# A change to a kernel

A Trainium2 kernel in Tile. Each change is traced through the code before it is run; then its result is given, and at the end why.

## The inputs

From the reference program:

~~~python
D_MODEL = 1024
BATCH = 1
SEQ = 256
DEPTH = 2
HEAD_DIM = 64
MOBA_HEADS = D_MODEL // (2 * HEAD_DIM)
MOBA_BLOCK = 256
MOBA_TOPK = 3
NSA_HEADS = D_MODEL // (2 * HEAD_DIM)
NSA_KV_GROUPS = 2
NSA_HEADS_PER_GROUP = NSA_HEADS // NSA_KV_GROUPS
NSA_CMP_BLOCK = 32
NSA_CMP_STRIDE = 16
NSA_CMP_HIDDEN = 256
NSA_SLC_BLOCK = 64
NSA_TOPN = 16
NSA_WINDOW = 512
NSA_FORCE_SCORE = 1e6
FOX_HEADS = D_MODEL // HEAD_DIM
D_FF = 4 * D_MODEL
REL_BUCKETS = 32
REL_MAX_DISTANCE = 1024
QUERY_BLOCK = 128
SEQ_ALIGN = MOBA_BLOCK
RMS_EPS = 1e-5
NEG_INF = -1e30
MOBA_W = MOBA_HEADS * HEAD_DIM
NSA_W = NSA_HEADS * HEAD_DIM
NSA_KV_W = NSA_KV_GROUPS * HEAD_DIM
EVEN_SPLITS = (MOBA_W, MOBA_W, MOBA_W, NSA_W) + (NSA_KV_W,) * 6 + (3 * NSA_HEADS,)
EVEN_IN = sum(EVEN_SPLITS)
FOX_W = FOX_HEADS * HEAD_DIM
ODD_SPLITS = (FOX_W, FOX_W, FOX_W, FOX_HEADS)
ODD_IN = sum(ODD_SPLITS)
N_BIAS_HEADS = MOBA_HEADS + NSA_HEADS
DEPTH_2 = 1
ATTN_HEADS = 8
ATTN_QK_DIM = 32
Q_BLOCK = 128
def setup_inputs(seed=0):
    out = dict(first_inputs(seed))
    for name, value in second_inputs(seed + 1).items():
        if name != "x":
            out[name + "_2"] = value
    return out
def setup_inputs(seed=0):
    import zlib
    import numpy as np
    out = dict(_drawn_inputs(seed))
    spreads = {}
    factors = {'mix_norm': 3.726,
     'cmp_pos_k': 7.781,
     'lambda_q1_2': 8.0,
     'lambda_k1_2': 8.0,
     'lambda_q2_2': 3.782,
     'lambda_k2_2': 34.928,
     'attn_subln_g_2': 2.985,
     'conv_b_2': 3.722,
     'ffn2_post_g_2': 3.587}
    for name, (base, spread) in spreads.items():
        noise = np.random.default_rng([zlib.crc32(name.encode()), seed]).standard_normal(out[name].shape)
        drawn = base * np.exp(spread * noise) if base else spread * noise
        out[name] = __import__('jax').numpy.asarray(drawn.astype(out[name].dtype))
    for name, factor in factors.items():
        out[name] = (out[name] * factor).astype(out[name].dtype)
    return out
~~~

## The kernel

This version passes the check below. Parts that the changes do not touch are left out, as marked.

~~~python
import math
from contextlib import ExitStack
import numpy as np
import concourse.bass as bass
import concourse.tile as tile
from concourse import mybir
F32 = mybir.dt.float32
F32R = mybir.dt.float32r
AF = mybir.ActivationFunctionType
OP = mybir.AluOpType
AX = mybir.AxisListType
BIG = 1e30
HUGE = 3e38
RAW, RING = 3, 3
LATES = 3, 4, 4, 2
LAG_T, LAG_V = 2, 3
STOP = None
class Chunk:
    __slots__ = ("ap", "n", "split", "spare", "raw", "hi", "lo", "at", "done", "ring", "both")
    def __init__(self, ap, n, split, spare):
        self.ap, self.n, self.split, self.spare = ap, n, split, spare
        self.raw = self.hi = self.lo = None
        self.at = 0
        self.done = False
class Stream:
    def __init__(self, K, chunks):
        self.K = K
        self.c = chunks
        self.split = [c for c in chunks if c.split]
        self.ring = [c for c in self.split if not c.spare]
        for i, c in enumerate(self.ring):
            c.ring = i
        self.loaded = self.prepped = self.used = 0
    def load(self, most=99):
        K = self.K
        while self.loaded < len(self.c) and most > 0:
            j = self.loaded
            if j >= RAW:
                o = self.c[j - RAW]
                if not (o.at == o.n if o.split else o.done):
                    return
            c = self.c[j]
# ... lines 43 to 46 left out
    def piece(self):
# ... lines 48 to 50 left out
        c = self.split[j]
        if c.raw is None or (not c.spare and c.ring >= RING and not self.ring[c.ring - RING].done):
            return False
        K, nc = self.K, self.K.nc
# ... lines 55 to 70 left out
        c.at = b
# ... lines 72 to 75 left out
    def pump(self, n=1):
        self.load()
        while n > 0 and self.piece():
            n -= 1
    def next(self):
        c = self.c[self.used]
        self.used += 1
        self.load()
        while c.split and c.at < c.n:
            assert self.piece(), self.used
        assert c.raw is not None
        return c
    def free(self, c):
        c.done = True
class Kern:
    def __init__(self, ctx, tc, A):
        self.tc, self.nc, self.A = tc, tc.nc, A
        self.sb = ctx.enter_context(tc.tile_pool(name="sb", bufs=1))
        self.ps = ctx.enter_context(tc.tile_pool(name="ps", bufs=1, space=bass.MemoryType.PSUM))
        self.late_turn = None
        self.deferred = []
    def t(self, shape, name, bufs=1, dt=F32):
        tl = self.sb.tile(shape, dt, name=name, tag=name, bufs=bufs)
        return tl
    def soon(self, n):
        return self.tc.high_priority(offset=n)
    def later(self, inst, than):
        self.tc.add_manual_dep(getattr(inst, "ins", inst), getattr(than, "ins", than).name, mybir.DependencyInfo(
            mybir.DependencyClass.NoSync, mybir.DependencyReason.DATA), reason="order")
    def bank(self, tag="b"):
        tl = self.ps.tile([128, 512], F32, name="ps_" + tag, tag="ps_" + tag, bufs={"b": 4, "p": 2}[tag])
        return tl
    def opair(self):
        tl = self.ps.tile([128, 2, 512], F32, name="ps_o", tag="ps_o", bufs=1)
        return tl
    def load_bc(self, tl, ap, n, eng=None):
        return (eng or self.nc.gpsimd).dma_start(
            tl, bass.AP(tensor=ap.tensor, offset=ap.offset, ap=[[0, 128], [1, n]]))
    def gain(self, name, idx=None, eng=None):
        g = self.t([128, 1024], "gain", 2)
        ap = self.A[name]
        ap = ap if idx is None else ap[idx]
        self.load_bc(g, ap, 1024, eng)
        return g
    def plan(self):
        A = self.A
        L = []
        def add(name, idx, n=2048, split=True, spare=False):
            L.append(Chunk(A[name][idx], n, split, spare))
# ... lines 125 to 137 left out
        def mlp(a, b, n, late):
# ... lines 139 to 142 left out
            for g in range(n):
                while rest and rest[0][2] == g:
                    name, idx, _ = rest.pop(0)
                    add(name, idx + (g,))
# ... lines 147 to 169 left out
    def mm(self, out, l, r, start, stop):
        self.last_mm = self.nc.tensor.matmul(out, l, r, start=start, stop=stop)
    def mmo(self, out, l, r, start):
        self.nc.tensor.matmul(out, l, r, start=start, stop=False, skip_group_check=True)
    def projB(self, c, f, ps, xx, w=256, quantum=4, one=True):
        m = min(w, 128)
        hi = c.hi[:, :8 * w].rearrange("p (k n) -> p k n", k=8)
        lo = c.lo[:, :8 * w].rearrange("p (k n) -> p k n", k=8)
        s = slice(f * m, f * m + m)
        for k in range(8):
            xh, xl = xx[:, k, :256], xx[:, k, 256:]
            if one:
                self.mm(ps[:m, :256], hi[:, k, s], xh, k == 0, False)
                self.mm(ps[:m, :256], hi[:, k, s], xl, False, False)
            else:
                self.mm(ps[:m], hi[:, k, s], xx[:, k, :], k == 0, False)
            self.mm(ps[:m, :256], lo[:, k, s], xh, False, k == 7)
            if k % quantum == quantum - 1:
                yield
    def addB(self, ps, dst):
        nc = self.nc
        m = dst.shape[0]
        tmp = self.t([128, 256], "tB", 2)
        nc.scalar.activation(tmp[:m], ps[:m, 256:512], AF.Copy)
        nc.vector.tensor_add(dst, ps[:m, :256], tmp[:m])
    def copyB(self, ps, dst, scale=1.0):
        self.nc.scalar.activation(dst, ps[:dst.shape[0], :256], AF.Copy, scale=scale)
    def chunkB(self, xx, evac):
        ws = self.ws
        c = ws.next()
        for f in range(2):
            ps = self.bank("p")
            for i, _ in enumerate(self.projB(c, f, ps, xx)):
                if i:
                    self.flush()
                    evac(f, ps)
                    if f:
                        ws.free(c)
                ws.pump()
                yield
    def smallB(self, xx, evac):
        c = self.ws.next()
        ps = self.bank("p")
        for k in range(8):
            xh, xl = xx[:, k, :256], xx[:, k, 256:]
            if k:
                self.mm(ps[:16, :256], c.hi[:, k], xl, False, False)
            self.mm(ps[:32, :256], c.both[:, k], xh, k == 0, k == 7)
            if not k:
                self.mm(ps[:16, :256], c.hi[:, k], xl, False, False)
        self.ws.free(c)
        z = self.t([128, 256], "tB", 2)
        self.copyB(ps, z[:32])
        def out():
            p2 = self.bank("p")
            for t in range(2):
                self.mm(p2[:, t * 16:t * 16 + 16], z[:32, t * 128:t * 128 + 128], self.add16[:32], True, True)
            evac(p2[:, :32].rearrange("p (t n) -> p t n", t=2))
        self.deferred.append(out)
    def projA(self, c, out, xx, k0, nk, n, start, stop, T=(0, 1)):
        hi = c.hi[:, :nk * n].rearrange("p (k n) -> p k n", k=nk)
        lo = c.lo[:, :nk * n].rearrange("p (k n) -> p k n", k=nk)
        for k in range(nk):
            for t in T:
                xh = xx[:, k0 + k, t * 128:t * 128 + 128]
                xl = xx[:, k0 + k, 256 + t * 128:256 + t * 128 + 128]
                self.mm(out[t], xh, hi[:, k], start and k == 0, False)
                self.mm(out[t], xh, lo[:, k], False, False)
                self.mm(out[t], xl, hi[:, k], False, stop and k == nk - 1)
            yield
    def chunkA(self, xx, n, evac):
        ws = self.ws
        ps = [self.bank("p") for _ in range(2)]
        for j in range(2):
            c = ws.next()
            for i, _ in enumerate(self.projA(c, [p[:, :n] for p in ps], xx, 4 * j, 4, n, j == 0, j == 1)):
                if i == 3:
                    ws.free(c)
                    if j:
                        for t in range(2):
                            evac(t, ps[t])
                ws.pump()
                yield
    def begin(self, xx, items):
        ws = self.ws
        todo = []
        o = self.opair()
        for n, evac in items:
            todo.append((n, evac, [ws.next() for _ in range(1 + (n > 256))]))
        after = []
        for t in range(2):
            if t:
                self.late_turn()
            for i, (n, evac, cs) in enumerate(todo):
                ps = (o[:, i] if not t and i < 2 else self.bank())[:, :n]
                for j, c in enumerate(cs):
                    nk = 8 // len(cs)
                    for i2, _ in enumerate(self.projA(c, {t: ps}, xx, nk * j, nk, n, j == 0, j + 1 == len(cs), (t,))):
                        if i2 % 4 == 3:
                            yield
                    if t:
                        ws.free(c)
                    ws.pump(2)
                f = evac(t, ps)
                if t:
                    self.flush()
                    if after[i]:
                        after[i]()
                    if f:
                        self.deferred.append(f)
                else:
                    after.append(f)
    def flush(self):
        while self.deferred:
            self.deferred.pop(0)()
    def feature_major(self, evac, func=AF.Copy, tag="b"):
        z = []
        def ev(t, ps):
            z.append(self.t([128, 384], "P", 5)[:, :256])
            self.nc.scalar.activation(z[t], ps, func)
            return out if t else None
        def out():
            for f in range(2):
                b = self.bank(tag)
                for i in range(2):
                    self.nc.tensor.transpose(b[:, i * 128:i * 128 + 128], z[i][:, f * 128:f * 128 + 128], self.ident)
                evac(f, b)
        return 256, ev
    def down(self, c, acc, hx, k0, start, stop, T=(0, 1)):
        hi = c.hi.rearrange("p (k n) -> p k n", k=2)
        lo = c.lo.rearrange("p (k n) -> p k n", k=2)
        for t in T:
            for h in range(2):
                s = slice(h * 512, h * 512 + 512)
                for k in range(2):
                    xh = hx[:, k0 + k, t * 128:t * 128 + 128]
                    xl = hx[:, k0 + k, 256 + t * 128:256 + t * 128 + 128]
                    self.mm(acc[t][h], xh, hi[:, k, s], start and k == 0, False)
                    self.mm(acc[t][h], xh, lo[:, k, s], False, False)
                    self.mm(acc[t][h], xl, hi[:, k, s], False, stop and k == 1)
                yield
    def split(self, hi, lo, src):
        self.nc.scalar.activation(hi, src, AF.Copy)
        self.nc.vector.tensor_sub(lo, src, hi)
    def turn(self, src, xx, k0, t, n=4, tag="b"):
        w = min(n, 4)
        for b in range(0, n, w):
            ps = self.bank(tag)
            for k in range(w):
                self.nc.tensor.transpose(ps[:, k * 128:k * 128 + 128],
                                         src[:, (b + k) * 128:(b + k) * 128 + 128], self.ident)
            s = slice(k0 + b, k0 + b + w)
            self.split(xx[:, s, t * 128:t * 128 + 128], xx[:, s, 256 + t * 128:256 + t * 128 + 128],
                       ps[:, :w * 128].rearrange("p (k n) -> p k n", k=w))
    def rstd(self, halves, junk, eps):
        nc = self.nc
        ss = self.t([128, 2], "ss", 4)
        for h in range(2):
            nc.scalar.activation(junk[:, h * 512:h * 512 + 512], halves[h], AF.Square, scale=1.0 / 32,
                                 accum_out=ss[:, h:h + 1])
        m = self.t([128, 1], "ms", 4)
        nc.vector.scalar_tensor_tensor(m, ss[:, 0:1], eps, ss[:, 1:2], op0=OP.add, op1=OP.add)
        r = self.t([128, 1], "rs", 4)
        self.last_pow = nc.gpsimd.tensor_tensor(r, m, self.mhalf, op=OP.pow)
        return r
    def scaled(self, dst, src, r, G):
        self.nc.vector.scalar_tensor_tensor(dst, src, r, G, op0=OP.mult, op1=OP.mult)
    H = (slice(0, 512), slice(512, 1024))
    def prenorm(self, t, G, eps):
        x = self.x[:, t, :]
        xn = self.t([128, 1024], "xn", 2)
        r = self.rstd([x[:, s] for s in self.H], xn, eps)
        for s in self.H:
            self.scaled(xn[:, s], x[:, s], r, G[:, s])
        return xn
    def attend(self, jobs):
        nc = self.nc
        flight, pend, todo = [], [], list(jobs)
        while todo or flight or pend:
# ... lines 349 to 352 left out
            J = at.get(LAG_T)
            if J:
                b = self.bank()
                P = J["P"][0]
# ... lines 357 to 363 left out
            J = at.get(LAG_V)
# ... lines 365 to 374 left out
            J = at.get(1)
            if J and "post" in J:
                J["post"](J)
            if todo and todo[0]["ready"]():
                J = todo.pop(0)
                J["age"] = 0
                flight.append(J)
                st = []
                for q, k in J["qk"]:
                    b = self.bank()
                    self.mm(b[:, 0:128], q[:, 0:128], k[:, 0:128], True, True)
                    self.mm(b[:, 128:384], q[:, 128:256], k[:, 0:256], True, True)
                    st.append(b)
                nm = self.t([128, 4], "nm", 4)
                J["P"] = []
                T0, T1, s0 = J["T"]()
                for m, b in enumerate(st):
                    s = s0 if s0 is not None else self.t([128, 384], "S", 3)
                    P = self.t([128, 384], "P", 5)
                    for j, (o, w, T) in enumerate(((0, 128, T0), (128, 256, T1))):
                        a = 2 * m + j
                        nc.vector.tensor_tensor_reduce(
# ... lines 397 to 404 left out
    def once(self, fn):
        box = []
        def get():
            if not box:
                box.append(fn())
            return box[0]
        return get
    def drive(self, main, side):
        alive = True
        for hold in main:
            if alive and not hold:
                alive = next(side, StopIteration) is not StopIteration
        if alive:
            for _ in side:
                self.ws.pump()
    def setup(self):
# ... lines 421 to 443 left out
        self.rowm = c[:, 1024:1026]
        self.heads = c[:, 1026:1034]
        self.add30 = c[:, 1034:1064]
        self.add16 = c[:, 1064:1080]
# ... lines 448 to 451 left out
        ps = self.bank()
# ... lines 453 to 464 left out
    def back(self, ap):
        step, n = ap.ap[-1]
        return bass.AP(tensor=ap.tensor, offset=ap.offset + step * (n - 1), ap=list(ap.ap[:-1]) + [[-step, n]])
    def start_norm(self, eps):
        xx = self.xx = self.t([128, 8, 512], "xx", 2, F32R)
        a = self.prenorm(0, self.G0, eps)
        self.ws.pump(1)
        self.turn(a, xx, 0, 0, 8)
        b = self.prenorm(1, self.G0, eps)
        self.ws.pump(1)
        def late():
            with self.soon(300):
                self.turn(b, xx, 0, 1, 8, "p")
        self.late_turn = late
    def even(self):
        nc, A, ws, xx = self.nc, self.A, self.ws, self.xx
        F = set()
# ... lines 482 to 492 left out
        kcv = vs[:, 1536:2048].rearrange("p (j n) -> p j n", j=2)
        gate = self.t([128, 2, 24], "gate")
        w2 = self.t([128, 416], "par")
        w2k = w2[:, :256].rearrange("p (a b n) -> p a b n", a=2, b=2)
# ... lines 497 to 502 left out
        T = self.T
        E = {}
        def B(dst, scale=1.0):
            return self.chunkB(xx, lambda f, ps: self.copyB(ps, dst[:, f], scale))
        def cmp_moves():
            lo, hi = slice(0, 64), slice(64, 128)
            nc.scalar.dma_start(c2[lo, :, 1, :], kcv[hi])
            nc.scalar.dma_start(c2[hi, :, 0, 0:255], kcv[lo, :, 1:256])
            self.later(nc.gpsimd.tensor_copy(c2[lo, :, 0, :], kcv[lo]), self.rel_load)
            self.later(nc.gpsimd.tensor_copy(c2[hi, :, 1, 0:255], kcv[hi, :, 1:256]), self.rel_load)
        def cmp_blocks(j):
            for g in range(2):
                src = c2[:, j, g, :].rearrange("p (n l) -> p l n", l=16)
                for h in range(2):
                    nc.vector.tensor_tensor(
                        blk[:, j, 8 * h:8 * h + 8, g, :], src[:, 0:16:2, h:h + 15],
                        pos[:, j, 8 * h:8 * h + 8, None].to_broadcast([128, 8, 15]), op=OP.add)
            bs = self.t([128, 1024], "gain", 2, F32R)[:, :960].rearrange("p (l a n) -> p l a n", l=16, a=2)
            self.split(bs[:, :, 0], bs[:, :, 1], blk[:, j].rearrange("p l g n -> p l (g n)"))
            return bs
        def cmp_first(j, bs):
            ps = self.bank("p")
            o, o2 = ps[:30, :256], ps[:60, :256]
            for b in range(2):
                c = ws.next()
                hi = c.hi.rearrange("p (l n) -> p l n", l=8)
                lo = c.lo.rearrange("p (l n) -> p l n", l=8)
                for l in range(8):
                    i = 8 * b + l
                    if i:
                        self.mm(o, bs[:, i, 0], lo[:, l], False, False)
                    self.mm(o2, bs[:, i].rearrange("p a n -> p (a n)"), hi[:, l], i == 0, i == 15)
                    if not i:
                        self.mm(o, bs[:, i, 0], lo[:, l], False, False)
                    if l == 7:
# ... lines 538 to 541 left out
            h = E["h%d" % j] = self.t([128, 256], "tB", 2)
            nc.vector.tensor_copy(h[:60], o2)
        def cmp_act(j):
            h = E["h%d" % j]
# ... lines 546 to 562 left out
        def cmp_second(j, hcm):
# ... lines 564 to 570 left out
            else:
                for ct in range(2):
                    self.mm(ps[:120, :64], hcm[:, ct], w2v[:, ct], ct == 0, ct == 1)
                nc.vector.tensor_tensor(vb[:120].rearrange("p (h d) -> p h d", h=8),
                                        ps[:120, None, :64].to_broadcast([120, 8, 64]),
                                        self.heads[:120, :, None].to_broadcast([120, 8, 64]), op=OP.mult)
        def cmp_softmax():
            cb = cbs[:, :240].rearrange("p (t h n) -> p t h n", t=2, h=8)
# ... lines 579 to 595 left out
        def cmp_weights(s):
            sm = self.t([128, 2, 8], "csm")
            nc.vector.tensor_reduce(sm, s, axis=AX.X, op=OP.add)
            nc.vector.reciprocal(sm, sm)
            nc.vector.tensor_mul(sm, sm, gate[:, :, 0:24:3])
            nc.vector.tensor_mul(sm, sm, self.rowm[:, :, None].to_broadcast([128, 2, 8]))
            nc.vector.tensor_mul(s, s, sm[:, :, :, None].to_broadcast([128, 2, 8, 15]))
        cpt = []
        def cmp_turn(s):
            for t in range(2):
                pt = w2[:, 128 * t:128 * t + 128]
                ps = self.bank("p")
                nc.tensor.transpose(ps[:120, :128], s[:, t].rearrange("p h n -> p (h n)"), self.ident)
                nc.scalar.activation(pt[:120], ps[:120, :128], AF.Copy)
                cpt.append(pt)
        def main():
            def ev(t, ps):
                nc.scalar.activation(gate[:, t], ps[:, 256:280], AF.Exp, scale=-1.0)
                nc.scalar.activation(nv[:, t], ps[:, :256], AF.Copy)
            yield from self.begin(xx, [(280, ev)])
            nc.vector.tensor_scalar(gate, gate, 1.0, None, op0=OP.add)
            nc.vector.reciprocal(gate, gate)
            for dst, src in ((pos, "pos"), (w2k[:, :, 0, :], "w_k2"), (w2k[:, :, 1, :], "w_k2"), (w2v, "w_v2")):
                self.later(nc.gpsimd.dma_start(dst, A[src]), self.rel_load)
            for i in range(2):
                yield from B(nq[:, 2 * i:2 * i + 2], -0.125)
            yield from B(kk)
            F.add("nv")
            yield from B(kcv)
            cmp_moves()
            yield from B(mq[:, 0:2], -0.125)
            b0, b1 = cmp_blocks(0), cmp_blocks(1)
            yield from cmp_first(0, b0)
            mkB = B(mk[:, 0:2])
            next(mkB)
# ... lines 631 to 634 left out
            cmp_second(0, hk)
            yield from mkB
            F.add("m0")
            s = cmp_softmax()
            yield
            yield from cmp_first(1, b1)
            cmp_weights(s)
            vA = self.chunkA(xx, 512, lambda t, ps: nc.scalar.activation(mv[:, t], ps, AF.Copy))
            hv = None
            for i, _ in enumerate(vA):
                yield
            hv = cmp_act(1)
# ... lines 647 to 651 left out
            cmp_turn(s)
            yield from mqB
            mkB = B(mk[:, 2:4])
            next(mkB)
            yield
            while "nO1" not in F:
                yield
            nsa_sum()
            yield from mkB
            F.add("m1")
            yield from self.early_out(F, "nsa", oT, (4, 6))
        oT = self.oT = self.t([128, 8, 512], "xx", 2, F32R)
        nO = [self.once(self.opair) for _ in range(2)]
        mO = self.once(self.opair)
        no = [self.t([128, 1024], "xn", 2) for _ in range(2)]
        nsum = self.t([128, 2, 8, 2], "nsum")
        nsa = [[], []]
        msum = self.t([128, 8, 2], "msum")
        jobs = []
        def nsa_out(b):
            def f(pend):
                r = self.t([128, 8, 2], "mr")
                nc.vector.reciprocal(r, nsum[:, b])
                for t in range(2):
                    nc.vector.tensor_mul(r[:, :, t], r[:, :, t], gate[:, t, b + 1:24:3])
                    o = no[t][:, 512 * b:512 * b + 512]
                    nc.vector.tensor_tensor(o.rearrange("p (h d) -> p h d", h=8),
                                            nO[b]()[:, t, :].rearrange("p (h d) -> p h d", h=8),
                                            r[:, :, t, None].to_broadcast([128, 8, 64]), op=OP.mult)
                F.add("nO%d" % b)
            return f
        def nsa_sum():
            for t in range(2):
                o = no[t]
                nc.gpsimd.tensor_tensor(o[:, :512], o[:, :512], o[:, 512:], op=OP.add)
                ps = self.bank("p")
                self.mm(ps, cpt[t][:120, :], vb[:120, :], True, True)
                nc.vector.tensor_add(o[:, :512], o[:, :512], ps)
                self.turn(o, oT, 4, t)
            F.add("nsa")
        def moba_out(pend):
            r = self.t([128, 8, 2], "mr")
            nc.vector.reciprocal(r, msum)
            for t in range(2):
                o = self.t([128, 1024], "xn", 2)
                nc.vector.tensor_tensor(o[:, :512].rearrange("p (h d) -> p h d", h=8),
                                        mO()[:, t, :].rearrange("p (h d) -> p h d", h=8),
                                        r[:, :, t, None].to_broadcast([128, 8, 64]), op=OP.mult)
                self.pre_out.append(lambda o=o, t=t: self.turn(o, oT, 0, t))
        for h in range(8):
            g = h // 4
            s = slice(g * 64, g * 64 + 64)
            Th = (self.back(T[:, 8 + h, 0:128]), self.back(T[:, 8 + h, 0:256]), None)
            for b in range(2):
                nsa[b].append(dict(
                    ready=lambda: "nv" in F, qk=[(nq[s, h % 4], kk[s, b])], T=lambda Th=Th: Th,
                    v=[nv[:, t, b * 128 + g * 64:b * 128 + g * 64 + 64] for t in range(2)],
                    O=nO[b], col=h * 64, first=h == 0, sum=nsum[:, b, h], ev="av"[h % 2]))
        jobs += nsa[0] + nsa[1]
        for b in range(2):
            nsa[b][-1]["after"] = lambda pend, b=b: pend.append(nsa_out(b))
        for h in range(8):
            s = slice(h % 2 * 64, h % 2 * 64 + 64)
            Th = (self.back(T[:, h, 0:128]), self.back(T[:, h, 0:256]), None)
            need = ("mv", "m%d" % (h // 4))
            jobs.append(dict(
                ready=lambda need=need: all(n in F for n in need), qk=[(mq[s, h // 2], mk[s, h // 2])],
                T=lambda Th=Th: Th, v=[mv[:, t, h * 64:h * 64 + 64] for t in range(2)], O=mO, col=h * 64,
                first=h == 0, sum=msum[:, h], ev="av"[h % 2]))
        jobs[-1]["after"] = lambda pend: pend.append(moba_out)
        self.pre_out = []
        self.drive(main(), self.attend(jobs))
    def early_out(self, F, flag, oT, ks):
        while flag not in F:
            yield
        ws = self.ws
        self.acc0 = [self.bank("p") for _ in range(2)]
        self.early = [(ws.next(), k) for k in ks]
        self.early_src = oT
        for i, (c, k) in enumerate(self.early):
            for _ in self.down(c, {0: self.acc0}, oT, k, i == 0, False, (0,)):
                ws.pump()
                yield
    def late_out(self, rest, epi, nlate=2):
        ws = self.ws
        acc = {0: self.acc0, 1: [self.bank() for _ in range(2)]}
        def run(c, src, k, start, stop, t):
            for _ in self.down(c, acc, src, k, start, stop, (t,)):
                pass
        for i, (c, k) in enumerate(self.early):
            run(c, self.early_src, k, i == 0, False, 1)
            ws.free(c)
# ... lines 744 to 755 left out
        def part(t):
            for c, src, k in late:
                run(c, src, k, False, k == rest[-1][1] and src is rest[-1][0], t)
                if t:
                    ws.free(c)
        self.finish(part, acc, epi, "p")
    def finish(self, part, acc, epi, tag):
# ... lines 763 to 767 left out
        part(1)
        if a is not None:
            xx = self.xx = self.t([128, 8, 512], "xx", 2, F32R)
            with self.soon(300):
# ... lines 772 to 775 left out
        def late():
            with self.soon(300):
                self.turn(b, xx, 0, 1, 8, "p")
        self.late_turn = late
    def add_x(self, t, acc):
        for s, a in zip(self.H, acc):
            x = self.x[:, t, s]
            self.nc.vector.tensor_add(x, x, a)
    def add_epi(self, G, eps):
        def epi(t, acc):
            self.add_x(t, acc)
            return self.prenorm(t, G, eps)
        return epi
    def final_epi(self, Gf, epsf, G, eps):
        def epi(t, acc):
            self.add_x(t, acc)
            x = self.x[:, t, :]
            xn = self.t([128, 1024], "xn", 2)
            r = self.rstd([x[:, s] for s in self.H], xn, epsf)
            for s in self.H:
                self.scaled(x[:, s], x[:, s], r, Gf[:, s])
            return self.prenorm(t, G, eps)
        return epi
    def post_epi(self, f, Gp, G, eps, out=None):
        def epi(t, acc):
            nc = self.nc
            xn = self.t([128, 1024], "xn", 2)
            r = self.rstd(acc, xn, eps)
            for s, a in zip(self.H, acc):
                x = self.x[:, t, s]
                self.scaled(xn[:, s], a, r, Gp[:, s])
                if f == 1.0:
                    nc.vector.tensor_add(x, x, xn[:, s])
                else:
                    nc.vector.scalar_tensor_tensor(x, xn[:, s], f, x, op0=OP.mult, op1=OP.add)
                if out is not None:
                    nc.sync.dma_start(out[t * 128:t * 128 + 128, s], x)
            if out is not None:
                return None
            return self.prenorm(t, G, eps)
        return epi
    def mlp(self, n, gated, late, epi):
        nc, ws, xx = self.nc, self.ws, self.xx
        self.mark = self.last_pow
        HX = [self.t([128, 3120], nm, 1, F32R)[:, :3072].rearrange("p (s a n) -> p s a n", s=3, a=2)
              for nm in ("q12", "k12")]
        sg = {}
        def hidden(g):
            return HX[g % 2][:, g // 2 % 3]
        def gate(f, ps):
            s = sg[f] = self.t([128, 384], "S", 3)[:, :256]
            self.addB(ps, s)
            nc.scalar.activation(s, s, AF.Silu)
        def up(g, f, ps):
            h = self.t([128, 384], "P", 5)[:, :256]
            if gated:
                self.addB(ps, h)
                nc.vector.tensor_mul(h, sg[f], h)
            else:
                s = self.t([128, 384], "S", 3)[:, :256]
                self.addB(ps, s)
                nc.vector.scalar_tensor_tensor(h, s, 0.0, s, op0=OP.max, op1=OP.mult)
            H = hidden(g)
            self.split(H[:, f, 0:256], H[:, f, 256:512], h)
        def chunk(evac):
            c = ws.next()
            for f in range(2):
                ps = self.bank()
                for _ in self.projB(c, f, ps, xx, one=False):
                    pass
                self.flush()
                if f:
                    ws.free(c)
                evac(f, ps)
                ws.pump(2)
        def square(g):
            def ev(t, ps):
                s = self.t([128, 384], "S", 3)[:, :256]
                h = self.t([128, 384], "P", 5)[:, :256]
                nc.scalar.activation(s, ps, AF.Relu)
                nc.vector.tensor_mul(h, s, s)
                return lambda: self.turn(h, hidden(g), 0, t, 2, "b" if t and g == 2 else "p")
            return 256, ev
        def gate0(t, ps):
            sg[t] = self.t([128, 384], "S", 3)[:, :256]
            nc.scalar.activation(sg[t], ps, AF.Silu)
        def up0(t, ps):
            h = self.t([128, 384], "P", 5)[:, :256]
            nc.vector.tensor_mul(h, ps, sg[t])
            return lambda: self.turn(h, hidden(0), 0, t, 2, "p")
        def gate1(f, ps):
            sg[f] = self.t([128, 384], "S", 3)[:, :256]
            nc.scalar.activation(sg[f], ps[:, :256], AF.Copy)
# ... lines 869 to 872 left out
        for _ in self.begin(xx, items):
# ... lines 874 to 876 left out
        for g in range(n):
            if gated and g > 1:
                chunk(gate)
            if g > (0 if gated else 2):
                chunk(lambda f, ps: up(g, f, ps))
            if 1 <= g < n - late + 1:
                c = ws.next()
# ... lines 884 to 888 left out
        def part(t):
            for i, c in enumerate(cs):
                for _ in self.down(c, acc, hidden(n - late + i), 0, False, i == late - 1, (t,)):
                    pass
                if t:
                    ws.free(c)
                ws.pump(2)
# ... lines 896 to 911 left out
    def fox(self):
        nc, A, ws, xx = self.nc, self.A, self.ws, self.xx
        F = set()
# ... lines 915 to 917 left out
        CB = self.t([128, 16, 256], "T16")
# ... lines 919 to 922 left out
        def forget(ps):
            nc.vector.tensor_add(z, ps, bf[:, None, :].to_broadcast([128, 2, 16]))
            zz = z.rearrange("p t h -> p (t h)")
            l = self.log1pexp(zz, 32)
            nc.vector.scalar_tensor_tensor(zz, zz, 0.0, l, op0=OP.min, op1=OP.subtract)
# ... lines 928 to 947 left out
        def cp(dst, ps):
            nc.scalar.activation(dst, ps, AF.Copy)
        Ts = {}
        def build(h):
            if h >= 16 or h in Ts:
                return
            s = self.t([128, 384], "S", 3)
            nc.gpsimd.tensor_tensor(s[:, 0:128], CB[:, h, 0:128], cq[:, 0, h:h + 1].to_broadcast([128, 128]),
                                    op=OP.subtract)
            nc.gpsimd.tensor_tensor(s[:, 128:384], CB[:, h, :], cq[:, 1, h:h + 1].to_broadcast([128, 256]),
                                    op=OP.subtract)
            nc.gpsimd.tensor_tensor(s[:, 0:128], s[:, 0:128], self.mask[:, 128:256], op=OP.add)
            nc.gpsimd.tensor_tensor(s[:, 256:384], s[:, 256:384], self.mask[:, 128:256], op=OP.add)
            Ts[h] = s
        def getT(h):
            build(h)
            build(h + 1)
            s = Ts[h]
            return s[:, 0:128], s[:, 128:384], s
        def B(dst, scale=1.0):
            return self.chunkB(xx, lambda f, ps: self.copyB(ps, dst[:, f], scale))
        def main():
            for i in range(4):
                if i == 0:
                    yield from self.begin(xx, [
                        (512, lambda t, ps: cp(v[:, t, 0:512], ps)),
                        self.feature_major(lambda f, ps: self.copyB(ps, q[:, f], -0.125))])
                    self.smallB(xx, forget)
                else:
                    if i == 2:
                        yield from self.chunkA(xx, 512, lambda t, ps: cp(v[:, t, 512:1024], ps))
                    yield from B(q[:, 2 * i:2 * i + 2], -0.125)
                yield from B(k[:, 2 * i:2 * i + 2])
                if i == 0:
                    cums()
                F.add(i)
            yield from self.early_out(F, "half", oT, (0, 2))
        oT = self.oT = self.t([128, 8, 512], "xx", 2, F32R)
        O = [self.once(self.opair) for _ in range(2)]
        sums = self.t([128, 16, 2], "fsum")
        self.pre_out = []
        def out(b):
            def f(pend):
                r = self.t([128, 8, 2], "mr")
                nc.vector.reciprocal(r, sums[:, 8 * b:8 * b + 8])
                for t in range(2):
                    o = self.t([128, 1024], "xn", 2)
                    nc.vector.tensor_tensor(o[:, :512].rearrange("p (h d) -> p h d", h=8),
                                            O[b]()[:, t, :].rearrange("p (h d) -> p h d", h=8),
                                            r[:, :, t, None].to_broadcast([128, 8, 64]), op=OP.mult)
                    if b:
                        self.pre_out.append(lambda o=o, t=t: self.turn(o, oT, 4, t))
                    else:
                        pend.append(lambda p, o=o, t=t: self.turn(o, oT, 0, t))
                if b == 0:
                    pend.append(lambda p: F.add("half"))
            return f
        jobs = []
        for h in range(16):
            s = slice(h % 2 * 64, h % 2 * 64 + 64)
            jobs.append(dict(
                ready=lambda h=h: h // 4 in F, qk=[(q[s, h // 2], k[s, h // 2])], T=lambda h=h: getT(h),
                v=[v[:, t, h * 64:h * 64 + 64] for t in range(2)], O=O[h // 8], col=h % 8 * 64,
                first=h % 8 == 0, sum=sums[:, h], ev="av"[h % 2]))
        jobs[7]["after"] = lambda pend: out(0)(pend)
        jobs[15]["after"] = lambda pend: out(1)(pend)
        self.drive(main(), self.attend(jobs))
    def mixer2(self):
        nc, A, ws, xx = self.nc, self.A, self.ws, self.xx
        F = set()
        big = self.t([128, 4096], "T16")
        T = big[:, 0:2048].rearrange("p (h n) -> p h n", h=8)
        q = big[:, 2048:3072].rearrange("p (a n) -> p a n", a=4)
        k = big[:, 3072:4096].rearrange("p (a n) -> p a n", a=4)
        v8 = self.t([128, 2048], "v8")
        v = v8[:, 0:1024].rearrange("p (t n) -> p t n", t=2)
        st = v8[:, 1024:2048].rearrange("p (g n) -> p g n", g=2)
        U = self.t([128, 3120], "q12")
        u = U.rearrange("p (a n) -> p a n", a=12)
        xs = U[:, 0:2048].rearrange("p (t n) -> p t n", t=2)
        yo = U[:, 2048:3072].rearrange("p (g n) -> p g n", g=2)
        XC = self.t([128, 3120], "k12")
# ... lines 1030 to 1034 left out
        hb = par[:, 64:112].rearrange("p (j h) -> p j h", j=3)
        for j, nm in enumerate(("dt_bias", "a_log", "d_skip")):
            self.later(self.load_bc(hb[:, j], A[nm], 16), self.mark)
        lamt = par[:, 128:256].rearrange("p (a n) -> p a n", a=4)
# ... lines 1039 to 1061 left out
        def dts(ps):
            z = self.t([128, 2, 16], "fz")
            nc.vector.tensor_add(z, ps, hb[:, None, 0, :].to_broadcast([128, 2, 16]))
            zz, dd = z.rearrange("p t h -> p (t h)"), dt.rearrange("p t h -> p (t h)")
            l = self.log1pexp(zz, 32)
            nc.vector.scalar_tensor_tensor(dd, zz, 0.0, l, op0=OP.max, op1=OP.add)
            nc.vector.scalar_tensor_tensor(a, dt, -1.0, acoef[:, None, :].to_broadcast([128, 2, 16]),
                                           op0=OP.mult, op1=OP.mult)
        def conv(f, ps):
            self.copyB(ps, u[:, f, 3:259])
            nc.scalar.activation(xc[:, f], ps[:, :256], AF.Identity, scale=cw[:, f, 3:4], bias=cw[:, f, 4:5])
            for w in range(3):
                nc.vector.scalar_tensor_tensor(xc[:, f], u[:, f, w:w + 256], cw[:, f, w:w + 1], xc[:, f],
                                               op0=OP.mult, op1=OP.add)
            nc.scalar.activation(xc[:, f], xc[:, f], AF.Silu)
        def ssm():
            while "xbc" not in F:
                yield
            bmt = self.t([128, 480], "m2b")[:, :256].rearrange("p (g n) -> p g n", g=2)
# ... lines 1081 to 1102 left out
            yield
            heads = "p (h d) -> p h d"
            for t in range(2):
                for b in range(2):
# ... lines 1107 to 1111 left out
                    nc.scalar.activation(xs[:, t, s], ps, AF.Copy)
                    xv = xs[:, t, s].rearrange(heads, h=8)
                    nc.vector.tensor_tensor(xdt[t][:, s].rearrange(heads, h=8), xv,
                                            dt[:, t, 8 * b:8 * b + 8, None].to_broadcast([128, 8, 64]), op=OP.mult)
                    nc.gpsimd.tensor_tensor(xv, xv, hb[:, 2, 8 * b:8 * b + 8, None].to_broadcast([128, 8, 64]),
                                            op=OP.mult)
                    yield
            items = [(c, g, b) for c in range(2) for g in range(2) for b in range(4)]
            xdec = self.t([128, 1024], "xn", 2)
            AH, W, Y = {}, {}, {}
            pv = "p (h n) -> p h n"
            def decay(i):
                if i < len(items):
                    c, g, b = items[i]
                    h0 = 8 * g + 2 * b
                    AH[i] = []
                    for nm, n, src, eng in (("S", 3, ah, nc.gpsimd), ("PT", 2, al, nc.vector)):
                        AH[i].append(self.t([128, 384], nm, n, F32R)[:, :256])
                        eng.tensor_tensor(AH[i][-1].rearrange(pv, h=2),
                                                self.tri[:, None, :].to_broadcast([128, 2, 128]),
                                                src[:, c, h0:h0 + 2, None].to_broadcast([128, 2, 128]), op=OP.mult)
            decay(0)
            for i in range(len(items) + 2):
                decay(i + 1)
                if i == 1:
                    nc.gpsimd.tensor_tensor(xdec.rearrange(heads, h=16), xdt[0].rearrange(heads, h=16),
                                            ed[:, 0, :, None].to_broadcast([128, 16, 64]), op=OP.mult)
                if i >= 2:
                    c, g, b = items[i - 2]
                    if (g, b) == (0, 0):
                        Y[c] = self.opair()
                    for h in range(2):
                        hh = 8 * g + 2 * b + h
                        self.mm(Y[c][:, g, (2 * b + h) * 64:(2 * b + h) * 64 + 64], W[i - 2][:, h],
                                xdt[c][:, hh * 64:hh * 64 + 64], True, True)
                    if b == 3:
                        s = self.H[g]
                        nc.vector.tensor_add(y[:, c, s], Y[c][:, g], xs[:, c, s])
                        if c:
                            nc.gpsimd.tensor_tensor(y[:, c, s], y[:, c, s], yo[:, g], op=OP.add)
                if i < len(items):
                    c, g, b = items[i]
                    ps = self.bank()
                    for j in range(2):
                        self.mm(ps[:, :256], mgt, AH[i][j], j == 0, j == 1)
                    E = self.t([128, 384], "P", 5)[:, :256]
                    nc.scalar.activation(E, ps[:, :256], AF.Exp)
                    W[i] = E.rearrange(pv, h=2)
                    nc.vector.tensor_tensor(W[i], W[i], cbm[:, None, 2 * c + g, :].to_broadcast([128, 2, 128]),
                                            op=OP.mult)
                if 4 <= i < 6:
                    g = i - 4
                    ps = self.bank()
                    self.mm(ps, bmt[:, g], xdec[:, self.H[g]], True, True)
                    nc.scalar.activation(st[:, g], ps, AF.Copy)
                if 6 <= i < 8:
                    g = i - 6
                    ps = self.bank()
                    self.mm(ps, xc[:, 10 + g, 128:256], st[:, g], True, True)
                    nc.vector.tensor_tensor(yo[:, g].rearrange(heads, h=8), ps.rearrange(heads, h=8),
                                            ed[:, 1, 8 * g:8 * g + 8, None].to_broadcast([128, 8, 64]), op=OP.mult)
                yield
            F.add("core")
        def ssm_end():
            G = self.gain("ssm_g")
            for t in range(2):
                o = self.t([128, 1024], "xn", 2)
                for g in range(2):
                    s = self.H[g]
                    nc.gpsimd.tensor_tensor(y[:, t, s], y[:, t, s], sz[:, t, s], op=OP.mult)
                    ss = self.t([128, 2], "ss", 4)
                    nc.scalar.activation(o[:, s], y[:, t, s], AF.Square, scale=1.0 / 16, accum_out=ss[:, 0:1])
                    nc.vector.tensor_scalar(ss[:, 1:2], ss[:, 0:1], 0.5, 4e-6, op0=OP.mult, op1=OP.add)
                    r = self.t([128, 1], "rs", 4)
                    nc.gpsimd.tensor_tensor(r, ss[:, 1:2], self.mhalf, op=OP.pow)
                    self.scaled(o[:, s], y[:, t, s], r, G[:, s])
                self.turn(o, oS, 0, t, 8)
                yield
        sz = xs
        oS = self.oS = self.t([128, 8, 512], "xx", 2, F32R)
        oA = self.oA = self.once(lambda: self.t([128, 8, 512], "xx", 2, F32R))
        def B(dst, scale=1.0):
            return self.chunkB(xx, lambda f, ps: self.copyB(ps, dst[:, f], scale))
        def main():
            def vcopy(t, ps):
                nc.scalar.activation(v[:, t], ps, AF.Copy)
            yield from self.begin(xx, [(512, vcopy), self.feature_major(lambda f, ps: conv(f, ps))])
            for j in range(1, 6):
                yield from self.chunkB(xx, lambda f, ps: conv(2 * j + f, ps))
                if j == 1:
                    self.smallB(xx, dts)
            F.add("xbc")
            sc = -float(np.float32(32 ** -0.5))
            for j in range(2):
                yield from B(q[:, 2 * j:2 * j + 2], sc)
            for j in range(2):
                yield from B(k[:, 2 * j:2 * j + 2])
            F.add("v")
            while "core" not in F:
                yield
            def gate(s, t, ps):
                nc.scalar.activation(sz[:, t, s], ps, AF.Tanh, scale=0.5)
                nc.vector.scalar_tensor_tensor(sz[:, t, s], sz[:, t, s], 1.0, ps, op0=OP.add, op1=OP.mult)
            for s in self.H:
                for i, _ in enumerate(self.chunkA(xx, 512, lambda t, ps: gate(s, t, ps))):
                    yield i % 2
            yield from ssm_end()
            F.add("ssm")
            yield from self.early_out(F, "ssm", oS, (0, 2))
        self.pre_out = []
        O = self.once(self.opair)
        sums = self.t([128, 8, 4], "dsum")
        def combine(h):
            def post(J):
                c = self.t([128, 2], "r2", 4)
                nc.vector.reciprocal(c, J["sum"][:, 2:4])
                nc.vector.tensor_mul(c, c, J["sum"][:, 0:2])
                nc.vector.tensor_scalar(c, c, nlam, None, op0=OP.mult)
                P1, P2 = J["P"]
                for j, (o, w) in enumerate(((0, 128), (128, 256))):
                    nc.vector.scalar_tensor_tensor(P1[:, o:o + w], P2[:, o:o + w], c[:, j:j + 1], P1[:, o:o + w],
                                                   op0=OP.mult, op1=OP.add)
            return post
        def attn_out(pend):
            r = self.t([128, 8, 2], "mr")
            nc.vector.reciprocal(r, sums[:, :, 0:2])
            heads = "p (h d) -> p h d"
            for t in range(2):
                o = self.t([128, 1024], "xn", 2)
                ov, o2 = o[:, :512].rearrange(heads, h=8), o[:, 512:].rearrange(heads, h=8)
                Ot = O()[:, t, :].rearrange(heads, h=8)
                nc.scalar.activation(o2, Ot, AF.Square)
                m = self.t([128, 8], "dm", 2)
                nc.vector.tensor_reduce(m, o2, axis=AX.X, op=OP.add)
                nc.vector.scalar_tensor_tensor(m, m, 1.0 / 64, r[:, :, t], op0=OP.mult, op1=OP.mult)
                nc.vector.tensor_mul(m, m, r[:, :, t])
                nc.vector.tensor_scalar(m, m, 1e-6, None, op0=OP.add)
                nc.gpsimd.tensor_tensor(m, m, self.mhalf.to_broadcast([128, 8]), op=OP.pow)
                nc.vector.tensor_tensor(ov, Ot, sub[:, None, :].to_broadcast([128, 8, 64]), op=OP.mult)
                nc.vector.tensor_mul(m, m, r[:, :, t])
                nc.vector.tensor_tensor(ov, ov, m[:, :, None].to_broadcast([128, 8, 64]), op=OP.mult)
                self.pre_out.append(lambda o=o, t=t: self.turn(o, oA(), 0, t))
        jobs = []
        for h in range(8):
            qk = []
            for m in range(2):
                p0 = h % 2 * 64 + m * 32
                qk.append((q[p0:p0 + 32, h // 2], k[p0:p0 + 32, h // 2]))
            Th = (T[:, h, 128:256], T[:, h, 0:256], None)
            jobs.append(dict(
                ready=lambda: "v" in F and "core" in F, qk=qk, T=lambda Th=Th: Th,
                v=[v[:, t, h * 64:h * 64 + 64] for t in range(2)], O=O, col=h * 64, first=h == 0,
                sum=sums[:, h], post=combine(h), ev="a"))
        jobs[7]["after"] = lambda pend: pend.append(attn_out)
        def side():
            yield from ssm()
            yield from self.attend(jobs)
        self.drive(main(), side())
def build_kernel(tc, A, out):
    with ExitStack() as ctx:
        K = Kern(ctx, tc, A)
        K.setup()
        dbg = A.get("dbg")
        def stop(name):
            if STOP == name:
                for t in range(2):
                    tc.nc.sync.dma_start(out[t * 128:t * 128 + 128], K.x[:, t])
                return True
            return False
        with tc.manual_schedule():
            K.start_norm(1e-5)
            K.rel_tables()
        K.even()
        K.late_out([(K.oT, 0), (K.oT, 2)], K.add_epi(K.gain("mlp_norm", 0), 1e-5))
        if stop("mix0"):
            return
        K.mlp(16, False, LATES[0], K.add_epi(K.gain("mix_norm", 1), 1e-5))
        if stop("mlp0"):
            return
        K.fox()
        K.late_out([(K.oT, 4), (K.oT, 6)], K.add_epi(K.gain("mlp_norm", 1), 1e-5))
        if stop("mix1"):
            return
        K.mlp(16, False, LATES[1], K.final_epi(K.gain("final_norm"), 1e-5, K.gain("ffn1_pre_g"), 1e-6))
        if stop("fin"):
            return
        K.mlp(11, True, LATES[2], K.post_epi(0.5, K.gain("ffn1_post_g"), K.gain("mix_pre_g"), 1e-6))
        if stop("ffn1"):
            return
        K.mixer2()
        K.late_out([(K.oS, 4), (K.oS, 6), (K.oA(), 0), (K.oA(), 2)],
                   K.post_epi(1.0, K.gain("mix_post_g"), K.gain("ffn2_pre_g"), 1e-6), 3)
        if stop("mix2"):
            return
        K.mlp(11, True, LATES[3], K.post_epi(0.5, K.gain("ffn2_post_g"), None, 1e-6, out))
def _cols(w, n):
    k = w.shape[0] // 128
    return w.reshape(k, 128, -1, n).transpose(2, 1, 0, 3).reshape(-1, 128, k * n)
def _halves(w):
    m = w.shape[1] // 512
    return w.reshape(2, 4, 128, m, 512).transpose(3, 0, 2, 1, 4).reshape(2 * m, 128, 2048)
def _rows(w):
    return w.reshape(-1, 2, 128, 1024).transpose(0, 2, 1, 3).reshape(-1, 128, 2048)
def _constants():
    p = np.arange(128)[:, None]
    j = np.arange(256)[None, :]
    n = np.arange(128)[None, :]
    f = np.float32
    dist = 128 + p - j
    c = np.concatenate([
        (p == n), (p <= n), np.ones((128, 128)), (p > n), dist, np.where(dist < 0, BIG, 0.0),
        (p >= 31), np.ones((128, 1)), (p // 15 == np.arange(8)[None, :]),
        (p % 30 == np.arange(30)[None, :]), (p % 16 == np.arange(16)[None, :])], axis=1).astype(f)
# ... lines 1325 to 1330 left out
def _layout(I):
    c = np.concatenate
    A = {"x": I["x"][0], "rel_bias": I["rel_bias"], "mix_norm": I["mix_norm"], "mlp_norm": I["mlp_norm"]}
# ... lines 1334 to 1376 left out
def kernel(**inputs):
    import concourse.bacc as bacc
    from concourse.bass_utils import run_bass_kernel_spmd
    I = {n: np.asarray(a) for n, a in inputs.items()}
    A = _layout(I)
    nc = bacc.Bacc("TRN2", target_bir_lowering=False, num_devices=1)
    arrays, aps = {}, {}
    for n, a in A.items():
        arrays["in_" + n] = a
        aps[n] = nc.dram_tensor("in_" + n, a.shape, mybir.dt.from_np(a.dtype), kind="ExternalInput").ap()
    out = nc.dram_tensor("out", (256, 1024), F32, kind="ExternalOutput").ap()
# ... lines 1388 to 1392 left out
~~~

## The check

Each version is built for the chip and then run in the instruction-level simulator with its race detector on. The run must end, and the outputs must be finite and agree with the reference within bounds. A version can fail by a data race, a semaphore race, a deadlock, NaN or inf, wrong values, a read of memory that it has not written, or a refusal by the build. The simulator fills memory that was never written with NaN and refuses most reads of bytes that still belong to an earlier tile. Tile gives a tile its slot at its first write; tiles of one tag take their slots in the order in which the code first writes them, while other ready work may be reordered; a deadlock over slots is found when the kernel is built.

## Change 1, to the kernel above

~~~diff
--- before.py
+++ after.py
@@ -237,7 +237,7 @@
                 self.mm(out[t], xh, lo[:, k], False, False)
                 self.mm(out[t], xl, hi[:, k], False, stop and k == nk - 1)
             yield
-    def chunkA(self, xx, n, evac):
+    def chunkA(self, xx, n, evac, ready=None):
         ws = self.ws
         ps = [self.bank("p") for _ in range(2)]
         for j in range(2):
@@ -246,6 +246,8 @@
                 if i == 3:
                     ws.free(c)
                     if j:
+                        while ready and not ready():
+                            yield
                         for t in range(2):
                             evac(t, ps[t])
                 ws.pump()
@@ -1207,14 +1209,13 @@
             for j in range(2):
                 yield from B(k[:, 2 * j:2 * j + 2])
             F.add("v")
-            while "core" not in F:
-                yield
             def gate(s, t, ps):
                 nc.scalar.activation(sz[:, t, s], ps, AF.Tanh, scale=0.5)
                 nc.vector.scalar_tensor_tensor(sz[:, t, s], sz[:, t, s], 1.0, ps, op0=OP.add, op1=OP.mult)
             for s in self.H:
-                for i, _ in enumerate(self.chunkA(xx, 512, lambda t, ps: gate(s, t, ps))):
-                    yield i % 2
+                yield from self.chunkA(xx, 512, lambda t, ps: gate(s, t, ps), lambda: "core" in F)
+            while "attn" not in F:
+                yield
             yield from ssm_end()
             F.add("ssm")
             yield from self.early_out(F, "ssm", oS, (0, 2))
@@ -1237,8 +1238,8 @@
             nc.vector.reciprocal(r, sums[:, :, 0:2])
             heads = "p (h d) -> p h d"
             for t in range(2):
-                o = self.t([128, 1024], "xn", 2)
-                ov, o2 = o[:, :512].rearrange(heads, h=8), o[:, 512:].rearrange(heads, h=8)
+                o = st[:, t]
+                ov, o2 = o.rearrange(heads, h=8), big[:, 2048 + 512 * t:2560 + 512 * t].rearrange(heads, h=8)
                 Ot = O()[:, t, :].rearrange(heads, h=8)
                 nc.scalar.activation(o2, Ot, AF.Square)
                 m = self.t([128, 8], "dm", 2)
@@ -1251,6 +1252,7 @@
                 nc.vector.tensor_mul(m, m, r[:, :, t])
                 nc.vector.tensor_tensor(ov, ov, m[:, :, None].to_broadcast([128, 8, 64]), op=OP.mult)
                 self.pre_out.append(lambda o=o, t=t: self.turn(o, oA(), 0, t))
+            F.add("attn")
         jobs = []
         for h in range(8):
             qk = []
~~~

### Trace

1. The diff, hunk by hunk.
 - `chunkA(..., ready=None)`: new parameter, default off for the callers in `even` and `fox`.
 - Inside `chunkA`, at the last trip (`i == 3`, `j` = 1): a wait loop before `evac`. It touches the two `ps_p` banks, held meanwhile.
 - `mixer2.main`: the "core" wait moves from before the gate projections into `chunkA`; `yield i % 2` becomes plain yields; a wait on "attn" precedes `ssm_end`.
 - `attn_out`: `o` moves from tag `xn` to `st[:, t]` (tile `v8`); the squares move to `big[:, 2048+512t:2560+512t]` (tile `T16`).
 - `F.add("attn")` after the loop over `t`.

2. Does the wait in `chunkA` end? `drive` steps `side` whenever `hold` is falsy, and `yield` gives None, so each trip of the wait advances `ssm()`. "core" is added after the loop `for i in range(len(items) + 2)`, which waits on no flag. `ssm` itself waits only on "xbc", which `main` has already added. The wait ends at the Python level.

3. Could holding both `p` banks block `ssm`? The banks' release needs `gate`, which overwrites `sz = xs`; that write must follow the reads of `xs` in `ssm`. If `ssm` first wrote a `p` tile after the `chunkA` matmuls, a slot cycle would appear. Count the trips: `projB` with quantum 4 yields 2 per `f`, so 4 per chunk; two q and two k chunks give 16 steps of `side` after "xbc" before the first `chunkA` matmul. The first parts of `ssm` show one yield, then 2 x 2 = 4, then the loop of 18. Printed PSUM allocations in that loop are `self.bank()` (tag `b`) and `self.opair()`. Some lines of `ssm` before the loop are left out; with 5 visible yields and any few more, they lie within the 16 steps, ahead of `chunkA`. No printed line makes a `p` tile in the held stretch.

4. Other takers of `p`: the deferred `out` of `smallB(xx, dts)` uses `bank("p")`, but it is run by `self.flush()` in the next `chunkB`, long before. `attend` prints `self.bank()`; its unseen lines are not guessed at. `early_out` takes two `p` banks after both `chunkA` calls and after `ssm_end`, whose `turn` uses the default tag `b`. PSUM remains 4 + 2 + 2 = 8 banks.

5. Is `sz` overwritten too early? The last reads of `xs` are `tensor_add(y[:, c, s], Y[c][:, g], xs[:, c, s])` for `i - 2` = 15, that is i = 17, the final trip. "core" follows it. `gate` is issued after `ready()` is true, for s = H[0]; for H[1] it is true at once. Program order is therefore read then write, and the framework turns it into a wait across VectorE and ScalarE. The closure reads `s` inside the same loop trip because `yield from` finishes before `s` changes.

6. The weight stream. `ws.free(c)` comes before the wait, so no chunk is held by it. `ssm` and `attend` take no chunks, so `ws.next()` is called in the same order: four for the gates, then the early pair. Pumping pauses during the wait, but `next` itself calls `load` and `piece`. Each earlier chunk is freed as before, so its assertion sees the same conditions.

7. Does the wait on "attn" end? After `ssm()`, `side` runs `attend(jobs)`. Jobs are ready on "v" and "core", both set without needing "ssm" or "attn". `jobs[7]["after"]` appends `attn_out` to `pend`, and `attend` loops `while todo or flight or pend`, so it cannot finish with `attn_out` still queued. Its last statement sets "attn". There is no mutual wait, since nothing in attention waits for `ssm_end`.

8. `st` as a destination. `st` is `v8[:, 1024:2048]` seen as [128, 2, 512], so `st[:, t]` is [128, 512], fits `"p (h d)"` with h = 8, and `turn` with n = 4 reads columns 0 to 511. The old tenants are the states: written at i = 4, 5, read as moving operand at i = 6, 7. `attn_out` is issued after "core", so these reads precede it. The V values are in `v8[:, 0:1024]`, disjoint. Every column of `st[:, t]` is written by `tensor_tensor(ov, Ot, ...)` before `turn` reads it. The dtype is F32, as with the former `xn` tile.

9. The squares in the q region. `q` is `big[:, 2048:3072]`; t = 0 covers 2048 to 2559, t = 1 covers 2560 to 3071. `T` ends at 2048 and `k` starts at 3072, so neither is touched. Are reads of `q` still outstanding? They are the `mm(b[:, ...], q[...], k[...])` of jobs 0 to 7, all issued before `attn_out`; the ScalarE write waits for these tracked reads. The Trainium skill page on PSUM lets ScalarE read fp32 PSUM, and `tensor_reduce` on VectorE then reads SBUF. No GpSimd operand is in PSUM: its `pow` uses `m`, an SBUF tile.

10. Lifetime of `st` up to `pre_out`. The two `turn` calls run in `late_out` or `finish` (partly left out). No later printed code makes a `v8` tile; `mlp` takes `q12`, `k12`, `S`, `P`. The tile is not released before its last read anyway.

11. Slots of `xn` and `xx`. `xn` in first-write order: `xdec`, two of `ssm_end`, then those of the epilogue. Two attention tiles are gone, so pressure falls. `xx`: current `xx`, `oS`, then `oA` lazily; `oA` needs the slot of `xx`, whose last reader is the second `chunkA`, already issued. `gain` still sees `ssm_g` before `mix_post_g` and `ffn2_pre_g`.

12. `ssm_end` now follows all of attention, so `y` and `sz` must survive it. Where `y` lives is in a left-out line. Attention's printed writes are tiles `P`, `S`, `nm`, `r2`, `dsum`, `mr`, `dm`, PSUM, plus `st` and the q region. Can `y` overlap those last two? `y` holds 2 x 1024 columns, written while `v` and `q` were already filled by `main`; an overlap with `q` would already spoil the operands of attention, and `st` holds only 1024 columns beside `v`. `sz` is in `q12`. Nothing visible overwrites them.

13. Weighing. All flag waits end, old readers precede the new writes, tag orders hold, and the arithmetic is unchanged. The riskiest new access is the write of `o2` over `q`, together with `p` banks held across the wait; the first closes with every QK matmul issued before `attn_out`, the second with `ps = self.bank()` in the `ssm` loop. The forecast is that the version passes, the left-out lines of `ssm` being the residual doubt.

Verdict before the run: it passes the check (chance of passing: 86 in 100).

### Result

The version passed the check.

## Why change 1 passed

A near version deadlocked:

~~~text
DeadlockException: Deadlock detected!
Tile gain_9378 (needed by I-9379, InstDMACopy from kernel.py::112) is waiting for a slot of tag 'gain' (without tag= or offset=, a tile's tag is its name) of pool 'sb' (bufs=2); all of that tag's slots are held by gain_9285, gain_9376.
Tile whi_9408 (needed by I-9410, InstActivation from kernel.py::314) is waiting for a slot of tag 'whi' (without tag= or offset=, a tile's tag is its name) of pool 'sb' (bufs=3); all of that tag's slots are held by whi_8933, whi_9092, whi_9245.
[cut]
~~~

From that version to this one:

~~~diff
--- before.py
+++ after.py
@@ -1239,6 +1239,6 @@
             heads = "p (h d) -> p h d"
             for t in range(2):
-                o = self.t([128, 1024], "xn", 2)
-                ov, o2 = o[:, :512].rearrange(heads, h=8), o[:, 512:].rearrange(heads, h=8)
+                o = st[:, t]
+                ov, o2 = o.rearrange(heads, h=8), big[:, 2048 + 512 * t:2560 + 512 * t].rearrange(heads, h=8)
                 Ot = O()[:, t, :].rearrange(heads, h=8)
                 nc.scalar.activation(o2, Ot, AF.Square)
~~~

The change makes `main` run `while "attn" not in F` before `ssm_end`, so `attn_out` is now issued before `ssm_end`'s two `xn` tiles. Tag `xn` has 2 slots. In the near version `attn_out` still took both with `o = self.t([128, 1024], "xn", 2)`, and their last readers, `self.pre_out.append(lambda o=o, t=t: self.turn(o, oA(), 0, t))`, run only after `main` ends. `ssm_end` needs an `xn` slot for its own `o`. The held tiles are freed by later `turn` calls, whose `ps_b` banks come after those of `ssm_end`'s `turn` in tag order. The result is a cycle.

The part of the message that is shown, which is cut, does not name `xn`. It shows followers: `gain_9378` finds both slots held, likely by `ssm_g` (`gain_9285`), which `ssm_end` cannot finish reading, and the first epilogue gain (`gain_9376`). `whi_9408` likely waits behind weight chunks held by stalled matmuls.

With `o = st[:, t]` and the squares in `big[:, 2048 + 512 * t:2560 + 512 * t]`, attention takes no `xn` slot. Both ranges are dead by then: `st` was last read at i = 7, `q` by job 7's score matmuls.

The deciding rule, first writes in tag order with bounded slots, is given with the check; the part of the message that is shown fits it, and the differing lines single out tag `xn`. In the kernel before change 1, `ssm_end` likely took its slots first, since `main` did not wait for attention.

The trace in hindsight. Steps 8, 9 and 11 together decided it: the new homes of `o` and the squares are free, and "Two attention tiles are gone". Step 11 stopped at "pressure falls", though; it did not say that with the wait on "attn" two attention tiles would fill both `xn` slots until `pre_out`, ahead of `ssm_end`, so the removal is required and not merely helpful. Step 7 followed only the Python flags for that wait. Steps 2, 3, 4, 7, 10 and 12 rested partly on left-out lines of `ssm`, `attend`, `late_out` and `finish`. The pass settles, for the build and simulator, the doubts about the held `p` banks and the place of `y`. A chip was not run.

To carry over. When a wait moves one producer ahead of another that shares a tag, list who holds each slot of the tag until which later call, and check that the second producer can get a slot before that call is issued.
